# A change to a kernel

A Trainium2 kernel in raw Bass. Each change is traced through the code before it is run; then its result is given, and at the end why.

## The inputs

From the reference program:

~~~python
D_MODEL = 1024
BATCH = 1
SEQ = 512
DEPTH = 2
GRID_W = 64
CTX_LEN = 256
EPS = 1e-6
NEG = -1e30
Q_BLOCK = 128
ROPE_DIM = 64
ROPE_THETA = 10000.0
A_HEADS = 8
A_KV_HEADS = 2
A_HEAD_DIM = ROPE_DIM
A_WINDOW = 128
B_HEADS = 4
B_HEAD_DIM = ROPE_DIM
C_HEADS = 4
C_Q_RANK = 256
C_KV_RANK = 128
C_NOPE_DIM = 128
C_ROPE_DIM = ROPE_DIM
C_V_DIM = 128
D_HEADS = 8
D_HEAD_DIM = 64
D_WIN_ROWS = 8
D_WIN_COLS = 16
MIX_EVEN = A_HEADS * A_HEAD_DIM + B_HEADS * 2 * B_HEAD_DIM
MIX_ODD = C_HEADS * C_V_DIM + D_HEADS * D_HEAD_DIM
EVEN_SPLITS = (A_HEADS * A_HEAD_DIM, A_KV_HEADS * A_HEAD_DIM, A_KV_HEADS * A_HEAD_DIM, B_HEADS * 2 * B_HEAD_DIM, B_HEADS * 2 * B_HEAD_DIM, B_HEADS * 2 * B_HEAD_DIM, MIX_EVEN)
ODD_SPLITS = (C_Q_RANK, C_KV_RANK, C_ROPE_DIM, D_HEADS * D_HEAD_DIM, D_HEADS * D_HEAD_DIM, D_HEADS * D_HEAD_DIM, MIX_ODD)
IN_EVEN = sum(EVEN_SPLITS)
IN_ODD = sum(ODD_SPLITS)
HEAD_DIM = 64
LRU_WIDTH = 512
LRU_BLOCKS = 8
LRU_BLOCK = LRU_WIDTH // LRU_BLOCKS
def setup_inputs(seed=0):
    out = dict(first_inputs(seed))
    for name, value in second_inputs(seed + 1).items():
        if name != "x":
            out[name + "_2"] = value
    return out
def setup_inputs(seed=0):
    import zlib
    import numpy as np
    out = dict(_drawn_inputs(seed))
    spreads = {}
    factors = {'ev_norm_g': 6.452,
     'ev_b_ada': 2.707,
     'ev_a_sink': 8.0,
     'ev_b_lambda': 8.0,
     'ev_b_subln_g': 7.434,
     'od_norm_g': 8.0,
     'od_b_ada': 4.064,
     'od_c_q_norm_g': 8.0,
     'od_c_kv_norm_g': 8.0,
     'od_d_rpb': 8.0,
     'l0_norm_mix_2': 3.319,
     'l0_norm_ffn_2': 4.245,
     'l0_mod_b_2': 3.597,
     'l0_conv_b_2': 8.0,
     'l0_lru_ba_2': 8.0,
     'l0_lru_bx_2': 8.0,
     'l0_cmp_pe_k_2': 8.0,
     'l0_cmp_w1_k_2': 4.308,
     'l0_cmp_w2_k_2': 4.307,
     'l1_norm_mix_2': 5.349,
     'l1_norm_ffn_2': 4.345,
     'l1_mod_b_2': 5.687}
    for name, (base, spread) in spreads.items():
        noise = np.random.default_rng([zlib.crc32(name.encode()), seed]).standard_normal(out[name].shape)
        drawn = base * np.exp(spread * noise) if base else spread * noise
        out[name] = jnp.asarray(drawn.astype(out[name].dtype))
    for name, factor in factors.items():
        out[name] = (out[name] * factor).astype(out[name].dtype)
    return out
~~~

## The kernel

This version passes the check below. Parts that the changes do not touch are left out, as marked.

~~~python
from contextlib import ExitStack
import numpy as np
import concourse.bass as bass
from concourse import mybir
F32 = mybir.dt.float32
F32R = mybir.dt.float32r
ALU = mybir.AluOpType
ACT = mybir.ActivationFunctionType
AXX = mybir.AxisListType.X
NEG = -1e30
LOW = -3e38
EPS = 1e-6
LAM_INIT = 0.2
# ... lines 14 to 19 stand in the diff
def _vec_layout():
    at = 0
    for name, n in (("c", 8), ("cc", 8), ("c2", 8), ("ev_g", 8), ("od_g", 8), ("l0m_g", 8), ("l0f_g", 8),
                    ("l1m_g", 8), ("l1f_g", 8), ("subln", 1), ("cq_g", 2), ("ckv_g", 1), ("conv_w", 16),
                    ("conv_b", 4), ("ba", 4), ("bx", 4), ("lam", 4), ("ev_b", 16),
# ... lines 25 to 29 left out
C_ID, C_ONE, C_COS, C_SIN, C_MA, C_CMP, C_DM, C_ROT, C_VALID = 0, 128, 256, 768, 1280, 1920, 2044, 2108, 2236
NCONST = 2237
# ... lines 32 to 35 left out
        self.at = {}
class Stream:
# ... lines 38 to 41 left out
    def wait_ge(self, signal, event):
        if self.eng is None:
            return
        value = event if isinstance(event, int) else signal.at[event]
        if self.met.get(id(signal), 0) < value:
            self.met[id(signal)] = value
            self.eng.wait_ge(signal.sem, value)
    def then_inc(self, signal, event=None, by=1):
        signal.n += by
        if event is not None:
            signal.at[event] = signal.n
        if self.eng is not None:
            self.last.then_inc(signal.sem, by)
        return signal.n
    def matmul(self, out, lhsT, rhs, start, stop):
        if self.eng is not None:
            self.last = self.eng.matmul(out, lhsT, rhs, start=start, stop=stop, skip_group_check=True)
        return self
# ... lines 60 to 63 left out
    def activation(self, out, in_, func, bias=0.0, scale=1.0, accum=None):
        if self.eng is not None and accum is None:
            self.last = self.eng.activation(out, in_, func, bias=bias, scale=scale)
        elif self.eng is not None:
            self.last = self.eng.activation(out, in_, func, bias=bias, scale=scale, accum_out=accum)
        return self
    def tensor_tensor(self, out, a, b, op):
        if self.eng is not None:
            self.last = self.eng.tensor_tensor(out, a, b, op)
        return self
    def tensor_scalar(self, out, a, s1, s2, op0, op1=None):
        if self.eng is not None and op1 is None:
            self.last = self.eng.tensor_scalar(out, a, s1, None, op0)
        elif self.eng is not None:
            self.last = self.eng.tensor_scalar(out, a, s1, s2, op0, op1)
        return self
    def scalar_tensor_tensor(self, out, a, s, b, op0, op1):
        if self.eng is not None:
            self.last = self.eng.scalar_tensor_tensor(out=out, in0=a, scalar=s, in1=b, op0=op0, op1=op1)
        return self
    def tensor_copy(self, out, a):
        if self.eng is not None:
            self.last = self.eng.tensor_copy(out, a)
        return self
    def memset(self, out, value):
        if self.eng is not None:
            self.last = self.eng.memset(out, value)
        return self
# ... lines 92 to 117 left out
    def dma_start(self, out, in_):
        if self.eng is not None:
            self.last = self.eng.dma_start(out, in_)
        return self
# ... lines 122 to 153 left out
def _ada_steps():
    loads, steps, after = [], [], {}
    i = 0
    for st, (w, c0, cds, g) in STAGES.items():
        for grp in range(6):
# ... lines 159 to 165 stand in the diff
            if st == "od" and kind == 2:
                cds = ("c",)
            rows = [n if len(cds) > 1 else grp % 2 for n in range(len(cds))]
            for j in range(2):
                for kh in range(2):
                    steps.append(("chunk", st, grp, kind, cds, rows, j, kh, i))
# ... lines 172 to 176 left out
ADA_LOADS, ADA_STEPS, ADA_AFTER = _ada_steps()
# ... lines 178 to 188 left out
def program(nc, A, out_d):
    ctx = ExitStack()
    with ctx:
        def sb(name, n):
            return ctx.enter_context(nc.sbuf_tensor(name, [128, n], F32))
        def signal(name):
            return Signal(ctx.enter_context(nc.semaphore(name)))
# ... lines 196 to 200 left out
        H, Hr = sb2("H", 6144)
        GB, GBr = sb2("GB", 6144 + 9984)
        RING, RINGr = sb2("RING", NRING * 2048)
        ADA = sb("ADA", NADA * 1024)
        WK, WKr = sb2("WK", 7680)
        ACC = sb("ACC", 1024)
        GATE = sb("GATE", 2048)
        CN = sb("CN", NCONST)
        VC = sb("VC", NVEC)
        SM = sb("SM", 344)
        EXQ = sb("EXQ", 960)
        PS = ctx.enter_context(nc.psum_tensor("PS", [128, 4096], F32))
        pe_product, pe_turned, pe_scores, pe_flipped, pe_attended = (
            signal(n) for n in ("pe_product", "pe_turned", "pe_scores", "pe_flipped", "pe_attended"))
        act_value, act_exp = signal("act_value"), signal("act_exp")
        dve_value, dve_mod, dve_max, dve_probs = (
            signal(n) for n in ("dve_value", "dve_mod", "dve_max", "dve_probs"))
        pool_value = signal("pool_value")
        of_pe = (pe_product, pe_turned, pe_scores, pe_flipped, pe_attended)
# ... lines 220 to 226 stand in the diff
        bias_in = [signal("bias_in0"), signal("bias_in1")]
# ... lines 228 to 234 stand in the diff
            for s in signals:
                s.at["end", stage] = s.n
        def since(e, stage):
            for s in (*of_pe, *of_act, *of_dve, *of_pool):
                e.wait_ge(s, ("end", stage))
        sm_at = [0]
        def small(n):
            a = sm_at[0]
            sm_at[0] += n
            assert sm_at[0] <= 344
            return SM[:, a:a + n]
        def vec(name, i=0, n=1):
            a, m = VEC[name]
            assert i + n <= m
            return VC[:, a + i:a + i + n]
        ident = CN[:, C_ID:C_ID + 128]
        ones = CN[:, C_ONE:C_ONE + 128]
        cosT = CN[:, C_COS:C_COS + 512]
        sinT = CN[:, C_SIN:C_SIN + 512]
        maskA = CN[:, C_MA:C_MA + 640]
# ... lines 255 to 260 stand in the diff
        for st in STAGES:
            for cd in STAGES[st][2]:
                shiftv[st, cd], scalev[st, cd] = small(8), small(8)
        mhalf = small(4)
        ssq, rsq = small(6), small(6)
        sms = [small(12) for _ in range(4)]
        lamn = small(1)
        l2 = small(2)
# ... lines 269 to 275 stand in the diff
        m8 = {n: small(8) for n in range(1, 4)}
        def brow(ap, n):
            return bass.AP(tensor=ap.tensor, offset=0, ap=[[0, 128], [1, n]])
        def Xt(t, a=0, b=1024):
            return X[:, t * 1024 + a:t * 1024 + b]
# ... lines 281 to 284 left out
        def Hh(st, k, a=0, b=512):
            s = 768 if wide(st) else 512
            return Hr[:, k * s + a:k * s + b]
        def Hl(st, k, a=0, b=512, h=Hr, x=Xr, g=GBr, w=WKr):
            if wide(st):
                return g[:, 10752 + k * 768 + a:10752 + k * 768 + b] if k < 7 else w[:, 6144 + a:6144 + b]
            if k < 4:
                return h[:, 4096 + k * 512 + a:4096 + k * 512 + b]
            return x[:, 2048 + k * 512 + a:2048 + k * 512 + b]
        def Hl_plain(st, k, a=0, b=512):
            return Hl(st, k, a, b, H, X, GB, WK)
        def Gt(k, a=0, b=768):
            return GB[:, k * 768 + a:k * 768 + b]
        def Bg(a, b):
            return GB[:, 6144 + a:6144 + b]
        def bank(i, a=0, b=512):
            return PS[:, i * 512 + a:i * 512 + b]
        def half(ap, h):
# ... lines 303 to 309 stand in the diff
        def ring_view(i, k):
            s, n = i % NRING, PLAN[i][2]
            return RING[:, s * 2048:s * 2048 + n].rearrange("p (k n) -> p k n", k=k)
# ... lines 313 to 333 left out
        def split_weights(i, k):
            v = split_views(i)
            kh = k // 2
# ... lines 337 to 369 left out
        def units_a():
            units = []
            for t in range(4):
# ... lines 373 to 390 left out
                for n in range(2):
                    pv = [(h, z * 128, 128, Bg(va + (4 + z) * 128 + h * 64, va + (4 + z) * 128 + h * 64 + 64),
                           half(bank(6, n * 128, n * 128 + 128), h)) for h in range(2) for z in range(2)]
                    units.append(dict(
# ... lines 395 to 397 left out
                        first=True, last=True, done=(t, 512, 768) if n == 1 else None))
# ... lines 399 to 577 left out
        def tensor(pe):
# ... lines 579 to 581 left out
            def next_bank(event, by):
                turn["at"] += 1
                b = turn["set"][turn["at"] % len(turn["set"])]
                take_bank(b, by)
                where[event] = b
                return b
            def take_bank(b, by):
                for s, event in emptied[b]:
                    pe.wait_ge(s, event)
                emptied[b] = by
            def ada(n):
                for _ in range(n):
                    if cur.i == len(ADA_STEPS) or not ada_step():
                        break
            def ada_until(i):
                while cur.i < i:
                    ada_step()
            def ada_step():
                what, st, grp, kind, cds, rows = ADA_STEPS[cur.i][:6]
# ... lines 601 to 619 left out
            def norm_mod(st, groups, by):
                for f in range(8):
                    for gi, tl in enumerate(groups):
                        b = next_bank(("turn", st, f, gi), by(f, gi))
                        for i, t in enumerate(tl):
                            pe.wait_ge(dve_value, ("xn", st, t))
                            pe.transpose(bank(b, i * 128, (i + 1) * 128),
                                         WK[:, t * 1024 + f * 128:t * 1024 + (f + 1) * 128], ident)
                        pe.then_inc(pe_turned, ("turn", st, f, gi))
# ... lines 629 to 637 left out
            def fm_split(st, i, m, tag, t, by, segs=LOC, then=None):
                Wh, Wl = split_weights(i, 8)
                c = slice(m * 128, (m + 1) * 128)
                for gi, (s0, n) in enumerate(segs):
                    b = next_bank(("p", tag, t, s0), by(s0))
                    for k in range(8):
                        pe.wait_ge(rest_signal(i), ("rest", i, k // 4))
                        wait_h(st, k, gi)
                        hh, hl = Hh(st, k, s0, s0 + n), Hl(st, k, s0, s0 + n)
# ... lines 647 to 652 left out
            def tm_split(st, i, c0, ncol, tag, by, tiles=range(4)):
                Wh, Wl = split_weights(i, 8)
                c = slice(c0, c0 + ncol)
                for t in tiles:
                    b = next_bank(("p", tag, t, 0), by(t))
                    for k in range(8):
                        pe.wait_ge(rest_signal(i), ("rest", i, k // 4))
                        wait_h(st, k, 0 if t < 4 else 1)
                        hh, hl = Hh(st, k, t * 128, (t + 1) * 128), Hl(st, k, t * 128, (t + 1) * 128)
# ... lines 662 to 665 left out
            def fm(i, ks_, m, tag, t, by, segs, src, ready, then=None):
                W = ring_view(i, ks_)
                pe.wait_ge(ring_in[i % NRING], ("ring", i))
# ... lines 669 to 677 left out
            def tm(i, ks_, c0, ncol, tag, by, tiles, src, ready):
                W = ring_view(i, ks_)
                pe.wait_ge(ring_in[i % NRING], ("ring", i))
# ... lines 681 to 689 left out
            def roped(tag, t):
                return lambda s0: [(act_value, ("raw", tag, t))] if s0 == 0 else copied(tag, t, s0)
            def rotate(tag, t, s0):
# ... lines 693 to 698 stand in the diff
                pe.then_inc(pe_product, ("rot", tag, t))
            def gated(tag, t):
                return lambda s0: [(dve_value, ("e", tag, t, s0))]
            def scores(tag, u, U):
                nh = len(U["heads"])
                for h in range(nh):
                    for d in range(U["nb"]):
                        by = (dve_max, ("masked", tag, u, h)) if U["masks"][h] is not None else (act_exp, ("exp", tag, u, h))
# ... lines 707 to 720 left out
            def turned(tag, u, U):
                pe.wait_ge(dve_probs, ("probs", tag, u))
                for gi, g in enumerate(U["groups"]):
# ... lines 724 to 728 left out
                    pe.then_inc(pe_flipped, ("flip", tag, u, gi))
                    if gi == 1:
                        yield
            def products(tag, u, U):
                blocks, by = U["pv"], {}
# ... lines 734 to 811 left out
            def ffn(st, gu, wd):
# ... lines 813 to 821 left out
                for hh in range(2):
                    for cj in range(6):
                        i = FIRST[wd] + hh * 6 + cj
                        Wh, Wl = split_weights(i, 4)
                        for z in range(4 if cj < 5 else 2):
                            f = cj * 4 + z
                            fz = hh * 22 + f
                            pe.wait_ge(dve_value, ("rest", i, z // 2))
                            pe.wait_ge(pool_value, ("al", wd, fz))
                            ah, al = AH_at(fz), AL_at(fz)
                            for t in range(4):
# ... lines 833 to 839 left out
                                if f == 21:
                                    pe.then_inc(pe_product, ("out", wd, t, hh))
                                elif t == 3:
# ... lines 843 to 864 stand in the diff
                    t = 2 * j + m
                    fm_split("ev", j, m, "qa", t, roped("qa", t), ALLT, rotate)
                    ada(2)
# ... lines 868 to 877 left out
            whole = lambda k, gi: wait_h("whole", k, gi)
# ... lines 879 to 892 left out
            def sub_norms(i):
                for at, step in diff_steps(i):
                    t, s0, n = UNITS["B"][at]["done"]
                    sq = sq_of(at, n)
# ... lines 897 to 1111 left out
        def scalar(act):
            cur = Cursor()
            def ada(n):
                for _ in range(n):
                    if cur.i == len(ADA_STEPS) or not ada_step():
                        break
            def ada_until(i):
                while cur.i < i:
                    ada_step()
# ... lines 1121 to 1136 left out
            def round_chunk(i):
                if i in split or not _is_split(i):
                    return
                split.add(i)
                act.wait_ge(ring_in[i % NRING], ("ring", i))
                if SPLIT_BEFORE[i] is not None:
                    act.wait_ge(pe_product, ("chunk", SPLIT_BEFORE[i]))
                for h, (w, hi, lo) in enumerate(split_views(i)):
                    act.activation(hi, w, ACT.Copy).then_inc(act_value, ("round", i, h))
            def norm_tile(st, t, signal_, event):
                act.wait_ge(signal_, event)
                act.activation(WK[:, t * 1024:(t + 1) * 1024], Xt(t), ACT.Square, accum=ssq[:, t:t + 1])
                act.then_inc(act_value, ("sq", st, t))
            def round_h(st, groups):
                for f in range(8):
                    for gi, (a, b) in enumerate(groups):
                        act.wait_ge(dve_value, ("mod_h", st, f, gi))
                        act.activation(Hh(st, f, a, b), Hl_plain(st, f, a, b), ACT.Copy)
                        act.then_inc(act_value, ("hh", st, f, gi))
                    if f == 3 and st != "ev":
                        round_chunk({"l0m": FIRST["l0_in1"], "l0f": FIRST["l0_gu"], "l1m": FIRST["l1_vw"],
                                     "l1f": FIRST["l1_gu"]}[st])
# ... lines 1159 to 1179 left out
            def exps(tag, u, U, hs):
                nk, sm = U["nk"], sms[u % 4]
                for h in hs:
# ... lines 1183 to 1191 left out
                    act.activation(P_at(u, h, 0, nk), src, ACT.Exp, bias=nm,
                                   scale=-1.0 if negated(tag, U) else U["scale"], accum=su)
# ... lines 1194 to 1229 left out
            def ffn(st, gu, wd, each):
                round_h(st, ((0, 512),))
                close(of_act, "norm " + st)
                for f in range(22):
# ... lines 1234 to 1241 left out
                    act.activation(WK[:, f % 2 * 512:f % 2 * 512 + 512], product(gu, 2 * f, 0, 512), ACT.Tanh,
                                   scale=0.5).then_inc(act_value, ("tanh", gu, f))
# ... lines 1244 to 1253 left out
                for hh in range(2):
                    for cj in range(6):
                        i = FIRST[wd] + hh * 6 + cj
                        round_chunk(i)
                        for z in range(4 if cj < 5 else 2):
                            fz = hh * 22 + cj * 4 + z
                            round_a(fz + 1)
                            if z == 0 and cj + hh * 6 < 11:
                                round_chunk(i + 1)
                            if hh and cj * 4 + z == 21:
                                for t in range(4):
                                    each(t)
# ... lines 1266 to 1281 stand in the diff
                since(act, "norm ev")
                for m in range(2):
                    rope("qa", 2 * j + m, ALLT)
# ... lines 1285 to 1295 left out
            attention("A", whole_wait)
# ... lines 1297 to 1308 left out
            def diff_out(tag, u, U):
# ... lines 1310 to 1314 left out
                k = act.activation(o, bank(U["ob"], 0, n), ACT.Copy).then_inc(act_value, ("o", tag, u))
# ... lines 1316 to 1328 left out
            for f in range(8):
# ... lines 1330 to 1332 left out
                act.activation(Ht(f, 0, 512), bank(where["turn", "od", f, 0]), ACT.Identity,
                               bias=shiftv["od", "c"][:, f:f + 1], scale=scalev["od", "c"][:, f:f + 1])
# ... lines 1335 to 1531 left out
        def vector(dve):
            cur = Cursor()
            def own(k):
                dve.wait_ge(dve_value, k)
            def ada(n):
                for _ in range(n):
                    if cur.i == len(ADA_STEPS) or not ada_step():
                        break
            def ada_until(i):
                while cur.i < i:
                    ada_step()
            def ada_step():
                what, st, grp, kind, cds, rows, j, kh, i = ADA_STEPS[cur.i]
# ... lines 1545 to 1555 left out
            def ada_chunk(st, grp, kind, cds, rows, j, kh, i):
                wv = ada_place(i).rearrange("p (k n) -> p k n", k=4)
# ... lines 1558 to 1573 left out
            def ada_apply(st, grp, kind, cds):
                half_ = grp % 2
                for cd in cds:
                    event = ("ada", st, grp, cd)
                    bias = vec(st + "_b", kind * 8 + half_ * 4, 4)
# ... lines 1579 to 1582 left out
                    else:
                        sv = scalev[st, cd][:, half_ * 4:half_ * 4 + 4]
                        own(dve.tensor_tensor(sv, ps, bias, ALU.add).then_inc(dve_value))
                        dve.scalar_tensor_tensor(sv, sv, 1.0, vec(STAGES[st][3], half_ * 4, 4), ALU.add, ALU.mult)
                    dve.then_inc(dve_value, ("mod", st, grp, cd))
            split = set()
            def rest(i):
                if i in split or not _is_split(i) or rest_on_pool(i):
                    return
                split.add(i)
                for h, (w, hi, lo) in enumerate(split_views(i)):
                    dve.wait_ge(act_value, ("round", i, h))
                    dve.tensor_tensor(lo, w, hi, ALU.subtract).then_inc(dve_value, ("rest", i, h))
            def norm_tile(st, t):
                dve.wait_ge(pool_value, ("rs", st, t))
                dve.tensor_scalar(WK[:, t * 1024:(t + 1) * 1024], Xt(t), rsq[:, t:t + 1], None, ALU.mult)
                dve.then_inc(dve_value, ("xn", st, t))
            def final_norm(name, t):
                gb = GB[:, 15104:16128] if name == "fin1" else H[:, 0:1024]
                dve.wait_ge(fin_in[name], name)
                dve.wait_ge(pool_value, ("rs", name, t))
# ... lines 1604 to 1613 stand in the diff
                def lower(f):
                    a, b = groups[0]
                    dve.wait_ge(act_value, ("hh", st, f, 0))
                    dve.tensor_tensor(Hl(st, f, a, b), Hl_plain(st, f, a, b), Hh(st, f, a, b), ALU.subtract)
                    dve.then_inc(dve_value, ("hl", st, f, 0))
                for f in range(8):
                    for gi, (a, b) in enumerate(groups):
                        mods(st, f, cds[gi])
                        dve.wait_ge(pe_turned, ("turn", st, f, gi))
                        sc, sh = scalev[st, cds[gi]][:, f:f + 1], shiftv[st, cds[gi]][:, f:f + 1]
                        dve.tensor_scalar(Hl_plain(st, f, a, b), bank(where["turn", st, f, gi], 0, b - a), sc, sh,
                                          ALU.mult, ALU.add)
                        dve.then_inc(dve_value, ("mod_h", st, f, gi))
# ... lines 1627 to 1641 left out
            def rope(tag, t, segs):
                d, i = dest(tag, t, 0, 512), ROPES.index((tag, t)) % 2
                dve.wait_ge(pe_product, ("rot", tag, t))
                own(dve.tensor_tensor(d, bank(where["rot", tag, t]), sinT, ALU.mult).then_inc(
                    dve_value, ("rs", tag, t)))
                dve.wait_ge(pool_value, ("rc", tag, t))
                dve.tensor_tensor(d, d, WK[:, i * 1024 + 512:i * 1024 + 1024], ALU.add).then_inc(
# ... lines 1649 to 1657 left out
            def maxima(tag, u, U):
                nk, sm, sink = U["nk"], sms[u % 4], U["sink"]
# ... lines 1660 to 1674 left out
                            dve.tensor_tensor_reduce(P_at(u, h, a0, a1), S[:, a0:a1], mask, -U["scale"], init, ALU.add,
                                                     ALU.min, nm)
# ... lines 1677 to 1683 left out
                        k = dve.tensor_scalar(nm, m, -U["scale"], None, ALU.mult).then_inc(dve_max)
# ... lines 1685 to 1749 left out
                dve.tensor_scalar(r, bank(where["sq", key], 0, nt), 1.0 / div, EPS, ALU.mult, ALU.add)
# ... lines 1751 to 1755 left out
            def out_proj(name, st, tiles, cds, each):
                for n, t in enumerate(tiles):
                    cd = cds[0] if t < 4 else cds[1]
# ... lines 1759 to 1770 left out
            def ffn(st, gu, wd, each):
# ... lines 1772 to 1788 left out
                for hh in range(2):
# ... lines 1790 to 1794 left out
                    for t in range(4):
# ... lines 1796 to 1798 left out
                        dve.wait_ge(act_value, ("gate", st, 4 + hh, "c2"))
                        if b > 2:
                            dve.wait_ge(pool_value, ("x", wd, b - 3))
                        dve.wait_ge(pe_product, ("out", wd, t, hh))
                        dve.tensor_tensor(tmp, bank(b), GATE[:, at:at + 512], ALU.mult)
                        dve.then_inc(dve_value, ("gated", wd, t, hh))
# ... lines 1805 to 1807 left out
            dve.wait_ge(const_in, "const")
            for key in ("c", "cc", "c2"):
                dve.wait_ge(act_value, ("cond", key))
# ... lines 1811 to 1842 stand in the diff
                    ada(2)
            rope("ka", 0, ALLT)
            for t in range(6):
# ... lines 1846 to 1851 left out
                dve.tensor_tensor(Ht(k), Hh("ev", k, 0, 768), Hl("ev", k, 0, 768), ALU.add)
# ... lines 1853 to 1890 left out
                dve.tensor_scalar(Ht(f, 512, 768), bank(where["turn", "od", f, 1], 0, 256),
                                  scalev["od", "cc"][:, f:f + 1], shiftv["od", "cc"][:, f:f + 1], ALU.mult, ALU.add)
# ... lines 1893 to 1939 left out
                dve.tensor_tensor(ex3, ex3, dm, ALU.add).then_inc(dve_value, ("bias", h))
# ... lines 1941 to 2157 left out
        def gpsimd(pool):
            cur = Cursor()
            def own():
                if pool_value.n:
                    pool.wait_ge(pool_value, pool_value.n)
            def ada(n):
                for _ in range(n):
                    if cur.i == len(ADA_STEPS) or not ada_step():
                        break
            def ada_until(i):
                while cur.i < i:
                    ada_step()
            def ada_step():
                what, st, grp, kind, cds, rows, j, kh, i = ADA_STEPS[cur.i]
                if what == "apply" and kind == 2 and st not in cur.allowed:
                    return True
                cur.i += 1
                if what == "chunk" and j == 0 and kh == 0:
# ... lines 2176 to 2183 stand in the diff
            def rest(i):
                if i in split or not _is_split(i) or not rest_on_pool(i):
                    return
                split.add(i)
                for h, (w, hi, lo) in enumerate(split_views(i)):
                    own()
                    pool.wait_ge(act_value, ("round", i, h))
                    pool.tensor_tensor(lo, w, hi, ALU.subtract).then_inc(pool_value, ("rest", i, h))
            def norm_tile(st, t):
                r = rsq[:, t:t + 1]
                own()
                pool.wait_ge(act_value, ("sq", st, t))
                pool.tensor_scalar(r, ssq[:, t:t + 1], 1.0 / 1024, EPS, ALU.mult, ALU.add).then_inc(pool_value)
                own()
                pool.tensor_tensor(r, r, mhalf[:, 0:1], ALU.pow).then_inc(pool_value, ("rs", st, t))
            def lower(st, gi, a, b):
                for f in range(8):
                    own()
                    pool.wait_ge(act_value, ("hh", st, f, gi))
                    pool.tensor_tensor(Hl(st, f, a, b), Hl_plain(st, f, a, b), Hh(st, f, a, b), ALU.subtract)
                    pool.then_inc(pool_value, ("hl", st, f, gi))
# ... lines 2205 to 2212 left out
            def power(key, i, nt):
                r = cn_r[i % 2][:, 0:nt]
                own()
                pool.wait_ge(dve_value, ("rs", key))
# ... lines 2217 to 2229 left out
            def ffn(st, gu, wd, each):
# ... lines 2231 to 2235 left out
                for fz in range(44):
# ... lines 2237 to 2242 left out
                    if fz == 22:
                        for t in range(4):
                            add(wd, t, 0, t, WK[:, 6144 + t % 3 * 512:6656 + t % 3 * 512])
                for t in range(4):
# ... lines 2247 to 2258 stand in the diff
                for m in range(2):
                    rope("qa", 2 * j + m)
                    ada(2)
# ... lines 2262 to 2268 left out
                pool.tensor_tensor(Ht(k), Hh("ev", k, 0, 768), Hl("ev", k, 0, 768), ALU.add)
# ... lines 2270 to 2292 left out
            pool.memset(EXQ[:, 0:768], 0.0).then_inc(pool_value)
# ... lines 2294 to 2345 left out
            for t in range(4):
                wb = t % 2 * 2048
                u, sq = WK[:, wb:wb + 512], WK[:, wb + 1536:wb + 2048]
# ... lines 2349 to 2387 left out
        def sync(sp):
            cur = Cursor()
            ring_at = [0]
            def ada(n):
                for _ in range(n):
                    if cur.i == len(ADA_STEPS) or not ada_step():
                        break
            def ada_until(i):
                while cur.i < i:
                    ada_step()
            def ada_load(i):
                if i < len(ADA_LOADS):
                    w, j = ADA_LOADS[i]
                    sp.dma_start(ada_place(i), A[w][j]).then_inc(ada_landed(i), ("ada_in", i), 16)
            def ada_step():
                what, st, grp, kind, cds, rows, j, kh, i = ADA_STEPS[cur.i]
# ... lines 2404 to 2406 left out
                if what == "chunk":
                    if kind == 2 and j == 0 and kh == 0:
                        w, c0 = STAGES[st][0], STAGES[st][1] + grp * 512
                        for n in rows:
                            sp.wait_ge(pool_value, ("acc", st, grp, n))
                            sp.dma_start(ACC[0:1, n * 512:(n + 1) * 512], A[w + "_b"][:, c0:c0 + 512])
                            sp.then_inc(bias_in[n], ("bias", st, grp, n), 16)
                    if i >= NEARLY:
                        sp.wait_ge(dve_mod, ("chunk", i))
                        ada_load(i + NADA)
                return what != "sum"
            def load():
                i = ring_at[0]
                ring_at[0] += 1
                if i < len(PLAN):
                    name, j, n = PLAN[i]
                    s = i % NRING
                    if i >= NRING:
                        sp.wait_ge(pe_product, ("chunk", i - NRING))
                    sp.dma_start(RING[:, s * 2048:s * 2048 + n], A[name][j]).then_inc(ring_in[s], ("ring", i), 16)
            def rpb(h):
                r = raw_at(h)
                for z in range(2):
                    src = bass.AP(tensor=A["rpb"].tensor, offset=h * 593 + 16, ap=[[1, 64], [31, 15], [1, 64]])
                    dst = r[64 * z:64 * z + 64, 64 * z:64 * z + 960].rearrange("p (r c) -> p r c", c=64)
                    sp.dma_start(dst, src).then_inc(rpb_in[h % 6], ("rpb", h), 16)
            def ffn(st):
                for f in range(22):
                    load()
                    ada(3)
                ada_until(ADA_AFTER[st, 5])
# ... lines 2438 to 2455 stand in the diff
                load()
            load()
            ada(2)
# ... lines 2459 to 2481 left out
            for h in range(6):
                sp.wait_ge(pool_value, ("raw", h))
# ... lines 2484 to 2690 left out
~~~

## The check

Each version is built for the chip and then run in the instruction-level simulator with its race detector on. The run must end, and the outputs must be finite and agree with the reference within bounds. A version can fail by a data race, a semaphore race, a deadlock, NaN or inf, wrong values, a read of memory that it has not written, or a refusal by the build. The simulator fills memory that was never written with NaN and refuses most reads of bytes that still belong to an earlier tile.

## Change 1, to the kernel above

~~~diff
--- before.py
+++ after.py
@@ -14,6 +14,9 @@
 NRING = 4
 NADA = 2
 NEARLY = 15
+FIRST_GROUPS = (0, 2, 1, 3)
+EARLY_AT = {**{i: 11 + i for i in range(4)}, **{i: i - 1 for i in range(8, 12)}, **{i: i - 4 for i in range(4, 8)},
+            **{i: i - 8 for i in range(12, 15)}}
 SPLIT = ("l0_in1", "l0_in2", "l0_in3", "l0_gts", "l1_vw", "l1_in", "l0_gu", "l0_wd", "l1_gu", "l1_wd")
 GELU_C = 0.7978845608028654
 VEC = {}
@@ -159,7 +162,7 @@
             for j in range(2):
                 for kh in range(2):
                     loads.append((w, (c0 // 256 + grp * 2 + j) * 2 + kh))
-            if st == "ev" and grp < 2:
+            if st == "ev" and grp < 4:
                 i += 4
                 continue
             kind = grp // 2
@@ -220,7 +223,7 @@
         of_act = (act_value, act_exp)
         of_dve = (dve_value, dve_mod, dve_max, dve_probs)
         of_pool = (pool_value,)
-        const_in, x_in = signal("const_in"), signal("x_in")
+        const_in, rest_in, x_in = signal("const_in"), signal("rest_in"), signal("x_in")
         ring_in = [signal(f"ring_in{i}") for i in range(NRING)]
         early_in = [signal(f"early_in{i}") for i in range(NEARLY)]
         ada_in = [signal(f"ada_in{i}") for i in range(NADA)]
@@ -228,7 +231,7 @@
         rpb_in = [signal(f"rpb_in{i}") for i in range(6)]
         fin_in = {n: signal(n + "_in") for n in ("fin1", "fin2")}
         stored = [signal(f"stored{t}") for t in range(4)]
-        every = (*of_pe, *of_act, *of_dve, *of_pool, const_in, x_in, *ring_in, *early_in, *ada_in, *bias_in,
+        every = (*of_pe, *of_act, *of_dve, *of_pool, const_in, rest_in, x_in, *ring_in, *early_in, *ada_in, *bias_in,
                  *rpb_in, *fin_in.values(), *stored)
         where = {}
         def close(signals, stage):
@@ -255,6 +258,8 @@
         rotT = CN[:, C_ROT:C_ROT + 128]
         sk = small(8)
         blam = WK[:, 7000:7256]
+        cpad = EXQ[:, 0:512]
+        length_at = lambda t: WK[:, t * 128:(t + 1) * 128]
         cond = {key: small(8) for key in ("c", "cc", "c2")}
         cond_th = {key: small(8) for key in ("c", "cc", "c2")}
         shiftv, scalev = {}, {}
@@ -269,7 +274,7 @@
         sink8 = small(8)
         gsub = small(1)
         cn_r = [small(4), small(4)]
-        cpair = small(16)
+        pick = small(2)
         l_e, l_s, l_q, l_p, m2sp, hba, hbx = (small(4) for _ in range(7))
         f0s = [small(1) for _ in range(4)]
         pbs = [small(1) for _ in range(2)]
@@ -303,7 +308,7 @@
             return ap[64 * h:64 * h + 64, :]
         def ada_place(i):
             if i < NEARLY:
-                return GB[:, i * 1024:(i + 1) * 1024]
+                return GB[:, EARLY_AT[i] * 1024:(EARLY_AT[i] + 1) * 1024]
             return ADA[:, (i % NADA) * 1024:(i % NADA + 1) * 1024]
         def ada_landed(i):
             return early_in[i] if i < NEARLY else ada_in[i % NADA]
@@ -693,6 +698,7 @@
                 if s0:
                     return
                 i = ROPES.index((tag, t)) % 2
+                pe.wait_ge(rest_in, "all")
                 pe.wait_ge(act_value, ("raw", tag, t))
                 b = next_bank(("rot", tag, t), [(dve_value, ("rs", tag, t))])
                 pe.matmul(bank(b), rotT, WK[:, i * 1024:i * 1024 + 512], True, True)
@@ -843,22 +849,54 @@
                                     pe.then_inc(pe_product)
                             pe_product.at["a_used", wd, fz] = pe_product.n
                         chunk_done(i)
-            b = next_bank("shift", [(dve_value, "shift")])
-            pe.wait_ge(const_in, "const")
-            pe.wait_ge(dve_value, "cpair")
-            for c in range(4):
-                if c == 2:
-                    ada(6)
-                wv = [ada_place(2 * c + kh).rearrange("p (k n) -> p k n", k=4) for kh in range(2)]
-                for f in range(2):
-                    at = bank(b, c * 4 + f * 2, c * 4 + f * 2 + 2)
-                    for k in range(8):
-                        pe.wait_ge(ada_landed(2 * c + k // 4), ("ada_in", 2 * c + k // 4))
-                        pe.matmul(at, wv[k // 4][:, k % 4, f * 128:(f + 1) * 128], cpair[:, 2 * k:2 * k + 2], k == 0,
-                                  k == 7)
-            pe.then_inc(pe_product, "shift")
-            ada_until(ADA_AFTER["ev", 3])
-            norm_mod("ev", [range(4), range(4, 6)], lambda f, gi: [(dve_value, ("mod_h", "ev", f, gi))])
+            turn["set"] = list(range(7))
+            pe.wait_ge(dve_value, "cpad")
+            take_bank(7, [(dve_value, ("first mods", 3))])
+            def first_sums(grp):
+                b = next_bank(("first sums", grp), [(act_value, ("first sums", grp))])
+                for j in range(2):
+                    for kh in range(2):
+                        i = grp * 4 + j * 2 + kh
+                        wv = ada_place(i).rearrange("p (k n) -> p k n", k=4)
+                        pe.wait_ge(ada_landed(i), ("ada_in", i))
+                        for k in range(4):
+                            pe.matmul(half(bank(b, j * 256, j * 256 + 256), k % 2),
+                                      cpad[:, (kh * 4 + k) * 64:(kh * 4 + k) * 64 + 64], wv[:, k, :],
+                                      kh == 0 and k < 2, kh == 1 and k > 1)
+                pe.then_inc(pe_product, ("first sums", grp))
+            def first_mods(grp):
+                pe.wait_ge(act_value, ("first sums", grp))
+                a = ACC[:, grp % 2 * 512:grp % 2 * 512 + 512] if grp < 2 else GATE[:, grp % 2 * 512:grp % 2 * 512 + 512]
+                for f in range(4):
+                    pe.matmul(bank(7, grp * 8 + f * 2, grp * 8 + f * 2 + 2), a[:, f * 128:(f + 1) * 128], pick, True,
+                              True)
+                pe.then_inc(pe_product, ("first mods", grp))
+            def first_turned(f):
+                for gi, tl in enumerate((range(4), range(4, 6))):
+                    b = next_bank(("turn", "ev", f, gi),
+                                  [(act_value, ("mod_h", "ev", f, 1)) if gi else (dve_value, ("mod_h", "ev", f, 0))])
+                    for i, t in enumerate(tl):
+                        pe.wait_ge(dve_value, ("xn", "ev", t))
+                        pe.matmul(bank(b, i * 128, (i + 1) * 128), Xt(t, f * 128, f * 128 + 128), length_at(t), True,
+                                  True)
+                    pe.then_inc(pe_turned, ("turn", "ev", f, gi))
+            first_sums(0)
+            first_sums(2)
+            first_mods(0)
+            first_mods(2)
+            pe.wait_ge(x_in, "x")
+            for f in range(4):
+                first_turned(f)
+            first_sums(1)
+            first_turned(4)
+            first_turned(5)
+            first_sums(3)
+            pe_product.at["early used"] = pe_product.n
+            first_mods(1)
+            first_mods(3)
+            first_turned(6)
+            first_turned(7)
+            turn["set"] = list(range(8))
             close(of_pe, "norm ev")
             for j in range(2):
                 for m in range(2):
@@ -1266,16 +1304,40 @@
             act.wait_ge(const_in, "const")
             for key in ("c", "cc", "c2"):
                 act.activation(cond_th[key], vec(key, 0, 8), ACT.Tanh, scale=0.5).then_inc(act_value, ("cond", key))
+            act.wait_ge(x_in, "x")
+            for t in range(6):
+                act.activation(H[:, t * 1024:(t + 1) * 1024], Xt(t), ACT.Square, accum=ssq[:, t:t + 1])
+                act.then_inc(act_value, ("sq", "ev", t))
+            def first_sums(grp):
+                act.wait_ge(pe_product, ("first sums", grp))
+                a = ACC[:, grp % 2 * 512:grp % 2 * 512 + 512] if grp < 2 else GATE[:, grp % 2 * 512:grp % 2 * 512 + 512]
+                act.activation(a, bank(where["first sums", grp]), ACT.Copy).then_inc(act_value, ("first sums", grp))
+            def first_norm(f):
+                act.wait_ge(dve_value, ("first mods", 2 + f // 4))
+                act.wait_ge(pe_turned, ("turn", "ev", f, 1))
+                act.activation(Hl_plain("ev", f, 512, 768), bank(where["turn", "ev", f, 1], 0, 256), ACT.Identity,
+                               bias=shiftv["ev", "cc"][:, f:f + 1], scale=scalev["ev", "cc"][:, f:f + 1])
+                k = act.then_inc(act_value, ("mod_h", "ev", f, 1))
+                act.wait_ge(dve_value, ("mod_h", "ev", f, 0))
+                act.activation(Hh("ev", f, 0, 512), Hl_plain("ev", f, 0, 512), ACT.Copy)
+                act.then_inc(act_value, ("hh", "ev", f, 0))
+                act.wait_ge(act_value, k)
+                act.activation(Hh("ev", f, 512, 768), Hl_plain("ev", f, 512, 768), ACT.Copy)
+                act.then_inc(act_value, ("hh", "ev", f, 1))
+            first_sums(0)
+            first_sums(2)
+            act.wait_ge(act_value, ("sq", "ev", 5))
+            for f in range(4):
+                first_norm(f)
+            round_chunk(0)
             act.wait_ge(dve_value, "lam sums")
             act.activation(l2, l2, ACT.Exp).then_inc(act_value, "lam exps")
-            ada(6)
-            act.wait_ge(dve_value, "lam")
-            for t in range(6):
-                norm_tile("ev", t, x_in, "x")
-            ada_until(ADA_AFTER["ev", 3])
-            round_h("ev", ((0, 512), (512, 768)))
+            first_sums(1)
+            first_sums(3)
+            for f in range(4, 8):
+                first_norm(f)
             close(of_act, "norm ev")
-            act.wait_ge(pe_turned, ("end", "norm ev"))
+            act.wait_ge(rest_in, "all")
             for j in range(2):
                 round_chunk(j)
                 round_chunk(j + 1)
@@ -1604,10 +1666,7 @@
                 dve.scalar_tensor_tensor(Xt(t), Xt(t), rsq[:, t:t + 1], gb, ALU.mult, ALU.mult)
                 dve.then_inc(dve_value, ("x", name, t))
             def mods(st, f, cd):
-                if st == "ev":
-                    own("shift")
-                else:
-                    own(("mod", st, f // 4, cd))
+                own(("mod", st, f // 4, cd))
                 own(("mod", st, 2 + f // 4, cd))
             def norm_mod(st, groups):
                 cds, behind_ = STAGES[st][2], []
@@ -1811,32 +1870,65 @@
                 own(dve.scalar_tensor_tensor(cond[key], cond_th[key], 1.0, vec(key, 0, 8), ALU.add, ALU.mult).then_inc(
                     dve_value))
                 dve.tensor_scalar(cond[key], cond[key], 0.5, None, ALU.mult).then_inc(dve_value, ("condition", key))
+            dve.wait_ge(pool_value, "cpad")
+            for n, cd in enumerate(("c", "cc")):
+                own(("condition", cd))
+                dve.tensor_copy(cpad[:, n::64], cond[cd]).then_inc(dve_value, "cpad")
+            dve.tensor_tensor(pick, ident[:, 0:2], ident[:, 64:66], ALU.add).then_inc(dve_value, "pick")
+            dve.tensor_scalar(gsub, vec("subln"), (1.0 - LAM_INIT) * 0.5, None, ALU.mult).then_inc(dve_value)
+            for t in range(6):
+                dve.wait_ge(pool_value, ("rs", "ev", t))
+                dve.tensor_scalar(length_at(t), ident, rsq[:, t:t + 1], None, ALU.mult)
+                dve.then_inc(dve_value, ("xn", "ev", t))
+            def first_mods(grp):
+                f = grp % 2 * 4
+                dve.wait_ge(pe_product, ("first mods", grp))
+                for n, cd in enumerate(("c", "cc")):
+                    d = (scalev if grp > 1 else shiftv)["ev", cd][:, f:f + 4]
+                    dve.tensor_tensor(d, bank(7, grp * 8, grp * 8 + 8)[:, n::2], vec("ev_b", grp * 4, 4), ALU.add)
+                    k = dve.then_inc(dve_value, ("first mods", grp))
+                    if grp > 1:
+                        own(k)
+                        dve.scalar_tensor_tensor(d, d, 1.0, vec("ev_g", f, 4), ALU.add, ALU.mult)
+                        dve.then_inc(dve_value, ("first mods", grp))
+            def first_norm(f):
+                own(("first mods", 2 + f // 4))
+                dve.wait_ge(pe_turned, ("turn", "ev", f, 0))
+                dve.tensor_scalar(Hl_plain("ev", f, 0, 512), bank(where["turn", "ev", f, 0]),
+                                  scalev["ev", "c"][:, f:f + 1], shiftv["ev", "c"][:, f:f + 1], ALU.mult, ALU.add)
+                dve.then_inc(dve_value, ("mod_h", "ev", f, 0))
+            def first_lower(f):
+                dve.wait_ge(act_value, ("hh", "ev", f, 0))
+                dve.tensor_tensor(Hl("ev", f, 0, 512), Hl_plain("ev", f, 0, 512), Hh("ev", f, 0, 512), ALU.subtract)
+                dve.then_inc(dve_value, ("hl", "ev", f, 0))
+            def norm_half(f0):
+                for f in range(f0, f0 + 4):
+                    first_norm(f)
+                    if f > f0:
+                        first_lower(f - 1)
+                first_lower(f0 + 3)
+            first_mods(0)
+            first_mods(2)
+            norm_half(0)
+            dve.wait_ge(rest_in, "rest")
             lw = WK[:, 7256:7384]
             dve.tensor_tensor(lw[:, 0:64], blam[:, 0:64], blam[:, 64:128], ALU.mult).then_inc(dve_value)
             own(dve.tensor_tensor(lw[:, 64:128], blam[:, 128:192], blam[:, 192:256], ALU.mult).then_inc(dve_value))
             dve.tensor_reduce(l2, lw.rearrange("p (a b) -> p a b", a=2), AXX, ALU.add).then_inc(dve_value, "lam sums")
             dve.tensor_scalar(sink8, sk, -1.0, None, ALU.mult).then_inc(dve_value)
-            dve.tensor_scalar(gsub, vec("subln"), (1.0 - LAM_INIT) * 0.5, None, ALU.mult).then_inc(dve_value)
+            rest(0)
             dve.wait_ge(act_value, "lam exps")
             own(dve.tensor_tensor(lamn, l2[:, 1:2], l2[:, 0:1], ALU.subtract).then_inc(dve_value))
             dve.tensor_scalar(lamn, lamn, -LAM_INIT, None, ALU.add).then_inc(dve_value, "lam")
-            for n, cd in enumerate(("c", "cc")):
-                own(("condition", cd))
-                dve.tensor_copy(cpair[:, n::2], cond[cd]).then_inc(dve_value, "cpair")
-            ada(6)
-            for t in range(6):
-                norm_tile("ev", t)
-            ada_until(ADA_AFTER["ev", 3])
-            dve.wait_ge(pe_product, "shift")
-            for n, cd in enumerate(("c", "cc")):
-                dve.tensor_tensor(shiftv["ev", cd], bank(where["shift"], 0, 16)[:, n::2], vec("ev_b", 0, 8), ALU.add)
-                dve.then_inc(dve_value, "shift")
-            norm_mod("ev", ((0, 512), (512, 768)))
+            first_mods(1)
+            first_mods(3)
+            norm_half(4)
             close(of_dve, "norm ev")
             for j in range(2):
                 rest(j)
                 rest(j + 1)
                 if j == 0:
+                    dve.wait_ge(rest_in, "all")
                     since(dve, "norm ev")
                 for m in range(2):
                     rope("qa", 2 * j + m, ALLT)
@@ -2176,8 +2268,7 @@
                     for n in rows:
                         before = ROW_BEFORE[st, grp, n]
                         own()
-                        if before is not None:
-                            pool.wait_ge(pe_product, before)
+                        pool.wait_ge(pe_product, ("first mods", 3) if before is None else before)
                         pool.memset(ACC[:, n * 512:(n + 1) * 512], 0.0).then_inc(pool_value, ("acc", st, grp, n))
                 return what != "sum"
             split = set()
@@ -2247,12 +2338,12 @@
                     add(wd, t, 1, 4 + t, WK[:, 6144 + (4 + t) % 3 * 512:6656 + (4 + t) % 3 * 512])
                     each(t)
             pool.memset(mhalf, -0.5).then_inc(pool_value)
-            ada(6)
+            pool.memset(cpad, 0.0).then_inc(pool_value, "cpad")
             for t in range(6):
                 norm_tile("ev", t)
-            ada_until(ADA_AFTER["ev", 3])
             lower("ev", 1, 512, 768)
             close(of_pool, "norm ev")
+            pool.wait_ge(rest_in, "all")
             since(pool, "norm ev")
             for j in range(2):
                 rest(j + 1)
@@ -2438,18 +2529,23 @@
                 for cj in range(12):
                     load()
             sp.dma_start(VC[:, :], A["vec"]).then_inc(const_in, by=16)
-            sp.dma_start(CN[:, :], A["const"]).then_inc(const_in, by=16)
-            sp.dma_start(sk, brow(A["sink"], 8)).then_inc(const_in, by=16)
-            sp.dma_start(blam, brow(A["blam"], 256)).then_inc(const_in, "const", 16)
+            sp.dma_start(CN[:, 0:256], A["const"][:, 0:256]).then_inc(const_in, "const", 16)
             for t in range(6):
                 src = A["x"][t * 128:(t + 1) * 128, :] if t < 4 else A["ctx"][(t - 4) * 128:(t - 3) * 128, :]
                 sp.dma_start(Xt(t), src).then_inc(x_in, "x", 16)
-            for i in range(NEARLY + NADA):
+            for i in (0, 1, 2, 3, 8, 9, 10, 11):
                 ada_load(i)
-            for i in range(NRING):
+            load()
+            sp.dma_start(sk, brow(A["sink"], 8)).then_inc(rest_in, by=16)
+            sp.dma_start(blam, brow(A["blam"], 256)).then_inc(rest_in, "rest", 16)
+            for i in (4, 5, 6, 7, 12, 13, 14, 15, 16):
+                ada_load(i)
+            load()
+            sp.dma_start(CN[:, 256:NCONST], A["const"][:, 256:NCONST]).then_inc(rest_in, "all", 16)
+            for i in range(2):
                 load()
-            ada(6)
-            ada_until(ADA_AFTER["ev", 3])
+            sp.wait_ge(pe_product, "early used")
+            ada_load(17)
             for j in range(2):
                 ada(2)
                 ada(2)
~~~

### Trace

1. Hunks in order.
- Constants: `EARLY_AT` permutes 15 early weight slots in GB.
- `_ada_steps`: ev groups 0 to 3 leave the step list, so `i` is 16 at group 4.
- Signals: `rest_in` is new.
- Views: `cpad` = EXQ 0:512, `length_at` = WK 0:768, `cpair` becomes `pick` (2 columns).
- `ada_place`: uses `EARLY_AT`.
- `rotate`: PE waits `rest_in` "all".
- PE: `first_sums`, `first_mods` (bank 7), `first_turned`.
- ACT: squares into H, sums copied to ACC/GATE, context norm, Hh.
- DVE: pad, pick, lengths, `first_mods`, halves of the norm, lambda work moved between them.
- Pool: cpad memset, ACC memset waits "first mods" 3.
- SP: CN split in two, reordered loads, `ada_load(17)` after "early used".

2. Slots. Chunks 0..3 go to 11..14, 8..11 to 7..10, 4..7 to 0..3, 12..14 to 4..6. This is a permutation of 0..14, ending at column 15360 of 16128. Does Hl overwrite live weights? Hl for f=0..3 covers GB 10752:13824, slots 10 to 13, which hold chunks 11, 0, 1, 2. DVE and ACT write it after DVE's `("first mods", 2)`, which follows PE's sums 0 and 2. Those chunks are spent. f=4..6 covers 13824:16128, chunks 2 and 3, also spent. f=7 is WK 6144:6912, clear of `blam` at 7000 and `length_at` below 768.

3. Chunks 15, 16, 17. 15 lands in ADA slot 1 through `ada_in[1]`, 16 in slot 0. `ada_load(17)` reuses slot 1 after `pe_product.at["early used"]`, taken right after `first_sums(3)`, the last reader of 15. Chunk 18 then follows `("chunk", 16)` into slot 0. PE's wait for 15 precedes 17's issue, so that semaphore has one meaning.

4. `first_sums(grp)`: lhsT is [128,64], rhs [128,256], output partitions 0:64 for even k and 64:128 for odd k. Start is set for kh=0, k=0 and k=1, one per half; k=2, 3 and kh=1 accumulate. For j=1 the start clears the bits of j=0's finished columns, but only bits, not data. `cpad` is zeroed by Pool, then columns n::64 (8 of them) get the two conditions. `pick` is ident 0:2 plus ident 64:66, so rows 0+64 and 1+65 are summed. The values agree with the removed shift formula; `vec("ev_b", grp*4, 4)` matches `kind*8 + half_*4`.

5. Scratch. ACT copies all 128 partitions of the sum bank to ACC (grp 0, 1) or GATE (2, 3), so lhsT is fully written. Pool's ACC memset waits for PE's `("first mods", 3)`, which protects both rows. H squares end at 6×1024=6144, exactly H; ACT waits `("sq","ev",5)` before writing Hh there.

6. Normalisation through PE: X.T times ident scaled by rsq gives the turned, scaled tile. DVE waits Pool's "rs", PE waits "xn" and `x_in`. Pool waits ACT's "sq". Shapes are [128,128] each, legal.

7. Can the engines block each other? PE issues sums 0, 2, mods 0, 2, then turned banks from seven. With f=3 reuse begins, and the emptying events of f=0 need only mods 2, already issued. ACT rounds chunk 0 before "lam sums"; DVE gives "lam sums", then waits round 0 in `rest(0)`, then "lam exps". No cycle appears. SP blocks only at "early used", whose inputs are all issued before it.

8. Bank 7. `first_mods(0)` increments, DVE then reads `bank(7, 0, 8)`. PE goes on to `first_mods(2)`, writing bank 7 columns 16:24 after only `act_value ("first sums", 2)`. Does DVE's read precede that write? No printed wait of PE on DVE lies between; `take_bank(7, ...)` comes once, before both. The bytes are disjoint, yet the Trainium skill's PSUM page says different columns of one bank and quadrant still collide. The same pattern recurs for groups 1 and 3. This is an unordered pair at bank level, though no byte is shared. Overlap in time depends on ACT's copy against two short DVE reads.

9. DMA semaphores. `const_in`: VC then CN 0:256, waited at 32, its total. `x_in` is waited at 96, its total. `rest_in`: `sk` +16, `blam` "rest" giving 32, then `CN[:, 256:NCONST]` "all" giving 48. DVE does `dve.wait_ge(rest_in, "rest")`, a wait for 32, an intermediate value. Is the third DMA issued only after that wait or after the first two landed? Between them SP runs nine `ada_load` calls and one `load()`; `load` waits only for `i >= NRING`, and here i=1. So SP issues the third with no wait at all, and all three can be in flight together.

10. The Trainium skill's DMA page states that completion is not FIFO per issuing engine, and that two in-flight DMAs sharing a semaphore can fill each other's count. Hence 32 can be reached by `sk` and CN, or by partial increments of all three, with `blam` not landed. DVE would then read `blam` and `sk` unordered. The passing parts use one signal per in-flight slot (`early_in`, `ring_in`) or wait for the total. This wait breaks that on every schedule of the issue order, since nothing orders the third increment with it.

11. Remaining places. `rotT`, cosines and masks are now guarded by `rest_in` "all" in PE's rotate, ACT, DVE and Pool; that value is the total. `round_chunk(0)` moved earlier, but the destinations in `split_views` are left out. ACT's removed `pe_turned` end wait is matched by its wait on turn (7,1), the last one. All printed `ADA_AFTER["ev", 3]` uses are gone.

12. Weighing: the arithmetic and slot reuse hold. Two faults remain. The bank 7 sharing is met earlier but touches distinct bytes. The `rest_in` wait for 32 with a third unordered DMA increment is ambiguous by construction and independent of timing. The forecast is a semaphore race on `rest_in`, with a bank conflict in bank 7 as the alternative.

Verdict before the run: it fails with a semaphore race (chance of passing: 17 in 100).

### Result

The version failed with a data race.

~~~text
RaceCondition: Single-core race (core 0)
READ(SM) without proper synchronization with prior op WRITE(SM) which is DVE instruction #9, but this READ is only synchronized with DVE instructions through #8.
Prior Instruction I-13132 : DVE TensorTensor out=[dt.float32@SM_set+268:[[344, 128], [1, 2]]] in=[dt.float32@CN_set:[[2237, 128], [1, 2]], dt.float32@CN_set+64:[[2237, 128], [1, 2]]] op=AluOpType.add  update:S[dve_value]++1
Current Instruction I-99 :  PE Matmult wait:S[act_value]>=10 out=[dt.float32@PS_set+3584:[[4096, 128], [1, 2]]] in=[dt.float32@SM_set+268:[[344, 128], [1, 2]], dt.float32@ACC_set:[[1024, 128], [1, 128]]] start_tensor_calc=True stop_tensor_calc=True tile_size=(128, 128) tile_position=(0, 0) 
~~~

## Trying a fix

The message names a read in SM by PE, I-99, waiting only `act_value` >= 10, against DVE's add I-13132 at SM+268. That add, with inputs at CN columns 0 and 64, is `pick`. DVE counts six increments for the three conditions, two for `cpad` and the ninth for `pick`. PE waits once for `"cpad"`, which is 8, so `first_mods(0)` may read `pick` early; the change's new `first_mods` lacks the wait. A repair must order the first read of `pick` after count 9. Waiting in `first_mods` leaves `first_sums` tied only to `cpad`. The same function also never waits for DVE's reads of bank 7 before writing it again, as step 8 noted. Steps 9 and 10 rightly found that `"rest"` waits for 32 while CN's increment is unordered, so the two row loads need their own signal.

~~~diff
--- before.py
+++ after.py
@@ -225,4 +225,5 @@
         of_pool = (pool_value,)
         const_in, rest_in, x_in = signal("const_in"), signal("rest_in"), signal("x_in")
+        rows_in = signal("rows_in")
         ring_in = [signal(f"ring_in{i}") for i in range(NRING)]
         early_in = [signal(f"early_in{i}") for i in range(NEARLY)]
@@ -232,5 +233,5 @@
         fin_in = {n: signal(n + "_in") for n in ("fin1", "fin2")}
         stored = [signal(f"stored{t}") for t in range(4)]
-        every = (*of_pe, *of_act, *of_dve, *of_pool, const_in, rest_in, x_in, *ring_in, *early_in, *ada_in, *bias_in,
+        every = (*of_pe, *of_act, *of_dve, *of_pool, const_in, rest_in, rows_in, x_in, *ring_in, *early_in, *ada_in, *bias_in,
                  *rpb_in, *fin_in.values(), *stored)
         where = {}
@@ -866,4 +867,6 @@
                 pe.then_inc(pe_product, ("first sums", grp))
             def first_mods(grp):
+                n = FIRST_GROUPS.index(grp)
+                pe.wait_ge(dve_value, ("first mods", FIRST_GROUPS[n - 1]) if n else "pick")
                 pe.wait_ge(act_value, ("first sums", grp))
                 a = ACC[:, grp % 2 * 512:grp % 2 * 512 + 512] if grp < 2 else GATE[:, grp % 2 * 512:grp % 2 * 512 + 512]
@@ -1911,5 +1914,5 @@
             first_mods(2)
             norm_half(0)
-            dve.wait_ge(rest_in, "rest")
+            dve.wait_ge(rows_in, "rest")
             lw = WK[:, 7256:7384]
             dve.tensor_tensor(lw[:, 0:64], blam[:, 0:64], blam[:, 64:128], ALU.mult).then_inc(dve_value)
@@ -2537,6 +2540,6 @@
                 ada_load(i)
             load()
-            sp.dma_start(sk, brow(A["sink"], 8)).then_inc(rest_in, by=16)
-            sp.dma_start(blam, brow(A["blam"], 256)).then_inc(rest_in, "rest", 16)
+            sp.dma_start(sk, brow(A["sink"], 8)).then_inc(rows_in, by=16)
+            sp.dma_start(blam, brow(A["blam"], 256)).then_inc(rows_in, "rest", 16)
             for i in (4, 5, 6, 7, 12, 13, 14, 15, 16):
                 ada_load(i)
~~~

PE now reads `pick` after DVE's ninth increment, rewrites bank 7 after DVE has read the preceding group, and both row and constant waits are for their signals' totals. The added waits close no cycle: before its `first_mods(1)` DVE needs only turns 0 to 3 and ACT's rounding and exponentials. One more semaphore is used. The remaining risk is the early `round_chunk(0)`, whose destination is left out, and other hidden ordering faults. Chance of passing: 77 in 100.

The patched version passed the check.

The run confirms the `"pick"` wait, which cures the reported race; the version was not run on a chip. No run tested the `"pick"` wait, the bank 7 waits or the `rows_in` hunks alone. In bank 7 PE now waits for DVE's read of one group before it writes the next, which keeps the two engines apart in one bank and quadrant. "needs only turns 0 to 3 and ACT's rounding and exponentials" omits `dve.wait_ge(rows_in, "rest")` and ACT's `("hh", "ev", f, 0)`. "need their own signal" is too strong: waiting for `"all"` would also serve.

## Why change 1 failed

The deciding rule, shown by the message and the code, is that a read on another engine needs a wait, direct or through a chain of other engines' waits, that reaches the writer's own increment or a later one. ACT's sums cannot carry `pick` to PE, because they come from products that themselves rest only on `cpad`. Before the change the small operand was `cpair`, and `pe.wait_ge(dve_value, "cpair")` reached its last copy.

On a chip the edge is missing too, and the Trainium skill's architecture overview calls unsynchronised access a real hazard. However, DVE issues `pick` straight after `cpad`, while PE still has two rounds of sums and an ACT copy ahead. A stale read is possible but unlikely (not run).

The trace in hindsight. The fault was missed in step 4, though what it says holds. It checked what `pick` holds ("rows 0+64 and 1+65 are summed") and never asked which wait brings it to PE. Step 5 checked the other operand, "so lhsT is fully written", and left the rhs open. The "pick" event appears in no printed wait of the failing version.

Step 7 is slightly off. After two sums banks, seven banks run out at f=2, gi=1, not at f=3. Its conclusion stands.

Steps 9 and 10 name a second fault, the wait for 32 on `rest_in` with a third transfer in flight. Their reasoning agrees with the Trainium skill's DMA page: CN's increment is ordered neither after the wait nor after the two that it counts. This run stopped without reporting it, and the patched version removes it with `rows_in`. Step 8's bank 7 overlap is also ordered there. Step 12's "Two faults remain" is one short, because it leaves out the missing wait for `pick`, and its forecast of a semaphore race on `rest_in` is not what the run reported.

To carry over. When a change adds a small constant built on one engine and read on another, find the producer's increment number and check that some wait on the reader's path, direct or through another engine, reaches it; an event name that nobody waits for is the sign to look. Do this for both operands of each new matmul.
